# A change to a kernel

A Trainium2 kernel in Tile. Each change is traced through the code before it is run; then its result is given, and at the end why.

## The inputs

From the reference program:

~~~python
D_MODEL = 2048
BATCH = 1
SEQ = 256
DEPTH = 2
CHUNK = 64
N_A_LAYERS = DEPTH // 2
N_B_LAYERS = DEPTH - N_A_LAYERS
RWKV_HEAD = 64
RWKV_HEADS = D_MODEL // RWKV_HEAD
DECAY_LORA = 96
AAA_LORA = 96
MV_LORA = 64
GATE_LORA = 256
N_MIX = 6
LNX_EPS = 1e-5 * RWKV_HEAD
FOX_HEAD = 128
FOX_HEADS = D_MODEL // FOX_HEAD
Q_BLOCK = 128
D_FF = 4 * D_MODEL
RMS_EPS = 1e-6
kernel_name = "rwkv7_fox_yoco_hybrid"
_drawn_inputs = setup_inputs
def setup_inputs(seed: int = 0) -> dict:
    key = jax.random.key(seed)
    ks = iter(jax.random.split(key, 40))
    D = D_MODEL
    nrm = lambda shape, scale: jax.random.normal(next(ks), shape, jnp.float32) * scale
    unif = lambda shape, lo, hi: jax.random.uniform(next(ks), shape, jnp.float32, lo, hi)
    na, nb = N_A_LAYERS, N_B_LAYERS
    return {
        "x": nrm((BATCH, SEQ, D), 1.0),
        "mix_norm": 1.0 + nrm((DEPTH, D), 0.02),
        "ffn_norm": 1.0 + nrm((DEPTH, D), 0.02),
        "final_norm": 1.0 + nrm((D,), 0.02),
        "rwkv_x_mix": unif((na, N_MIX, D), 0.0, 1.0),
        "rwkv_w_rkv": nrm((na, 3, D, D), D ** -0.5),
        "rwkv_w0": unif((na, D), -6.0, -1.0),
        "rwkv_w1": nrm((na, D, DECAY_LORA), D ** -0.5),
        "rwkv_w2": nrm((na, DECAY_LORA, D), 0.5 * DECAY_LORA ** -0.5),
        "rwkv_a0": nrm((na, D), 0.1),
        "rwkv_a1": nrm((na, D, AAA_LORA), D ** -0.5),
        "rwkv_a2": nrm((na, AAA_LORA, D), AAA_LORA ** -0.5),
        "rwkv_v0": nrm((na - 1, D), 0.1),
        "rwkv_v1": nrm((na - 1, D, MV_LORA), D ** -0.5),
        "rwkv_v2": nrm((na - 1, MV_LORA, D), MV_LORA ** -0.5),
        "rwkv_g1": nrm((na, D, GATE_LORA), D ** -0.5),
        "rwkv_g2": nrm((na, GATE_LORA, D), GATE_LORA ** -0.5),
        "rwkv_k_k": 0.85 + nrm((na, D), 0.02),
        "rwkv_k_a": 1.0 + nrm((na, D), 0.02),
        "rwkv_r_k": nrm((na, RWKV_HEADS, RWKV_HEAD), 0.1),
        "rwkv_lnx_w": 1.0 + nrm((na, D), 0.02),
        "rwkv_lnx_b": nrm((na, D), 0.02),
        "rwkv_w_o": nrm((na, D, D), D ** -0.5),
        "kv_norm": 1.0 + nrm((D,), 0.02),
        "w_kvf": nrm((D, 2 * D + FOX_HEADS), D ** -0.5),
        "b_f": nrm((FOX_HEADS,), 0.1),
        "fox_w_q": nrm((nb, D, D), D ** -0.5),
        "fox_w_o": nrm((nb, D, D), D ** -0.5),
        "mlp_w_up": nrm((DEPTH, D, D_FF), D ** -0.5),
        "mlp_w_down": nrm((DEPTH, D_FF, D), D_FF ** -0.5),
    }
def setup_inputs(seed=0):
    import zlib
    import numpy as np
    out = dict(_drawn_inputs(seed))
    spreads = {}
    factors = {'final_norm': 25.468,
     'rwkv_w1': 4.344,
     'rwkv_w2': 4.286,
     'rwkv_k_k': 17.761,
     'rwkv_k_a': 4.313,
     'rwkv_lnx_w': 5.174,
     'rwkv_lnx_b': 4.873,
     'kv_norm': 16.942,
     'b_f': 2.721,
     'ffn_norm': 2.735}
    for name, (base, spread) in spreads.items():
        noise = np.random.default_rng([zlib.crc32(name.encode()), seed]).standard_normal(out[name].shape)
        drawn = base * np.exp(spread * noise) if base else spread * noise
        out[name] = __import__('jax').numpy.asarray(drawn.astype(out[name].dtype))
    for name, factor in factors.items():
        out[name] = (out[name] * factor).astype(out[name].dtype)
    return out
~~~

## The kernel

This version passes the check below. Parts that the changes do not touch are left out, as marked.

~~~python
import math
from collections import deque
from contextlib import ExitStack
import numpy as np
import concourse.bass as bass
import concourse.tile as tile
from concourse import mybir
from concourse._compat import with_exitstack
F32 = mybir.dt.float32
F32R = mybir.dt.float32r
F16 = mybir.dt.float16
AF = mybir.ActivationFunctionType
ALU = mybir.AluOpType
PSUM = bass.MemoryType.PSUM
DRAM = bass.MemoryType.DRAM
P = 128
T = 256
D = 2048
KT = D // P
FF = 4 * D
CH = 64
NCH = T // CH
NPAIR = D // P
HEADS = 16
LN_EPS = 1e-5 * 64
RMS_EPS = 1e-6
CDEC = math.exp(-0.5)
NEG = -1.0e30
WK, WSP = 2, 4
WARM = 16
VEC = ["mix0", "mix1", "ffn0", "ffn1", "fin", "kvn", "xm0", "xm1", "xm2", "xm3", "xm4", "xm5",
       "w0", "a0", "kk", "ka", "rk", "lnw", "lnb"]
VIX = {n: i for i, n in enumerate(VEC)}
C32 = {"ident": 128, "mle": 64, "mlt": 64, "nmlt": 64, "onesbd": 128, "scan": 256, "causal": 128}
C16 = {"ib0t": 64, "ids": 64, "ib0": 64, "ib1": 64, "ib2": 64, "ib3": 64, "ib4": 64, "ib5": 64}
def _offsets(d):
    o, r = 0, {}
    for k, n in d.items():
        r[k] = (o, n)
        o += n
    return r, o
C32_OFF, C32_N = _offsets(C32)
C16_OFF, C16_N = _offsets(C16)
def shape_constants():
# ... lines 45 to 53 left out
    c["scan"] = np.tile((np.arange(T) % CH != 0)[None, :], (P, 1))
# ... lines 55 to 68 left out
ENG = {
# ... lines 70 to 73 left out
MIX = {
# ... lines 75 to 77 left out
STREAMS_A = (["first", "ln", "h", "la", "lw", "mk"] + [n for u in range(8) for n in (f"gk{u}", f"prep{u}")] + ["lg", "gate"]
             + ["mr"] + [f"gr{u}" for u in range(8)] + ["mv"] + [f"gv{g}" for g in G4] + [f"inv{u}" for u in range(8)])
STREAMS_B = [f"rec{u}" for u in range(8)] + ["wo2", "wo3", "wo0", "wo1", "xl0", "xl1"] + [f"wt{g}" for g in G4]
ORDER_A = STREAMS_A
ORDER_B = STREAMS_B
class Tape:
    def __init__(self):
        self.ops = None
    def record(self, gen):
        self.ops, self.step = [], 0
        for _ in gen:
            self.step += 1
        ops, self.ops = self.ops, None
        return ops
class Tap:
    def __init__(self, tape, eng, letter):
        self._t, self._e, self._l = tape, eng, letter
    def __getattr__(self, name):
        f = getattr(self._e, name)
        def call(*a, **k):
            if self._t.ops is None:
                return f(*a, **k)
            self._t.ops.append((self._l, self._t.step, f, a, k))
        return call
def emit(stream, op):
    return op[2](*op[3], **op[4])
@with_exitstack
def trunk_kernel(ctx: ExitStack, tc: tile.TileContext, xin, vecs, bfv, c32, c16, w_rkv, w1, w2, a1, a2, g1, g2,
# ... lines 106 to 109 left out
    PE, S, V, G, Q = (Tap(tape, e, n) for e, n in ((nc.tensor, "P"), (nc.scalar, "S"), (nc.vector, "V"),
                                                   (nc.gpsimd, "G"), (nc.sync, "Q")))
    mm = PE.matmul
    act = S.activation
    dma = ldma = sdma = Q.dma_start
    cpool = ctx.enter_context(tc.tile_pool(name="const", bufs=1))
    wraw = ctx.enter_context(tc.tile_pool(name="wraw", bufs=4))
    wsp = ctx.enter_context(tc.tile_pool(name="wsp", bufs=5))
    big = ctx.enter_context(tc.tile_pool(name="big", bufs=1))
    psm = ctx.enter_context(tc.tile_pool(name="psm", bufs=4, space=PSUM))
    pss = ctx.enter_context(tc.tile_pool(name="pss", bufs=4, space=PSUM))
    dpool = ctx.enter_context(tc.tile_pool(name="scratch", bufs=1, space=DRAM))
    opA = big.tile([P, KT, 2, T], F32R, name="opA")
    opB = big.tile([P, KT, 2, T], F32R, name="opB")
    opAH, opAL, opBH, opBL = opA[:, :, 0, :], opA[:, :, 1, :], opB[:, :, 0, :], opB[:, :, 1, :]
    xT = big.tile([P, KT, T], F32, name="xT")
    xsrc = xin.rearrange("(k p) t -> p k t", p=P)
    XG = ((0, 4), (4, 8), (8, 12), (12, 14), (14, 16))
    for k0, k1 in XG:
        dma(xT[:, k0:k1, :], xsrc[:, k0:k1, :])
    vec = cpool.tile([P, len(VEC) * KT], F32, name="vec")
    dma(vec, vecs)
    k32 = cpool.tile([P, C32_N], F32, name="k32")
    dma(k32, c32)
    k16 = cpool.tile([P, C16_N], F16, name="k16")
    dma(k16, c16)
    bf = cpool.tile([HEADS, 1], F32, name="bf")
    dma(bf, bfv)
    ones = cpool.tile([P, P], F32, name="ones")
    G.memset(ones, 1.0)
    eps_r = cpool.tile([P, 1], F32, name="eps_r")
    G.memset(eps_r, RMS_EPS)
    eps_l = cpool.tile([P, 1], F32, name="eps_l")
    G.memset(eps_l, LN_EPS)
    negv = cpool.tile([P, 2 * KT], F32, name="negv")
    def C(n):
        o, m = (C32_OFF[n] if n in C32_OFF else C16_OFF[n])
        return (k32 if n in C32_OFF else k16)[:, o:o + m]
    def vcol(n, k):
        i = VIX[n] * KT + k
        return vec[:, i:i + 1]
    def cp(n, o, i):
        if ENG[n] == "S":
            S.copy(o, i)
        else:
            (V if ENG[n] == "V" else G).tensor_copy(o, i)
    def tt(n, o, a, b, op):
        (V if ENG[n] == "V" else G).tensor_tensor(o, a, b, op=op)
    def side(name):
        return pss.tile([P, 512], F32, tag="side", name=name)
    def bcast(ap, n):
        return ap[:, None, :].to_broadcast([ap.shape[0], n, ap.shape[1]])
    def load_split(src, p, nk, n, per=1, wraw=wraw, wsp=wsp):
        raw = wraw.tile([p, nk, n], F32, tag="wr", name="wr")
        if callable(src):
            src(raw)
        else:
            dma(raw, src)
        hl = []
        for k in range(0, nk, per):
            h = wsp.tile([p, per, n], F32R, tag="wh", name="wh")
            S.copy(h, raw[:, k:k + per, :])
            lo = wsp.tile([p, per, n], F32R, tag="wl", name="wl")
            V.tensor_tensor(lo, raw[:, k:k + per, :], h.bitcast(F32), op=ALU.subtract)
            hl += [(h[:, i, :], lo[:, i, :]) for i in range(per)]
        return hl
    def mm3(ps, wh, wl, xh, xl, first, last, bank_first=True):
        mm(ps, wh, xh, start=first and bank_first, stop=False, skip_group_check=True)
        mm(ps, wh, xl, start=False, stop=False, skip_group_check=True)
        mm(ps, wl, xh, start=False, stop=last, skip_group_check=True)
    def by_pair(w, k0, col):
        def load(raw):
            for q in range(2):
                dma(raw[q * CH:(q + 1) * CH], w[(k0 + q) * P:(k0 + q + 1) * P, col:col + 512]
                    .rearrange("(h v) n -> v h n", h=2))
        return load
    def gemm_steps(w, col, xh, xl, evac, ks=None, ps=None, ready=None, pairs=False):
        ks = list(range(KT)) if ks is None else list(ks)
        if ps is None:
            ps = []
        fresh = not ps
        if fresh:
            ps += [psm.tile([P, 2, T], F32, tag="mm", name="mm") for _ in range(2)]
        for k0 in ks[::2]:
            hl = load_split(by_pair(w, k0, col) if pairs else
                            w[k0 * P:(k0 + 2) * P, col:col + 512].rearrange("(k p) n -> p k n", p=P), P, 2, 512)
            for kk in range(2):
                k = k0 + kk
                assert ready is None or ready(k)
                h, lo = hl[kk]
                for m in range(4):
                    mm3(ps[m // 2][:, m % 2, :], h[:, m * P:(m + 1) * P], lo[:, m * P:(m + 1) * P],
                        xh[:, k, :], xl[:, k, :], k == ks[0] and fresh, k == KT - 1, m % 2 == 0)
                yield
        if evac is not None:
            for b in range(2):
                evac(b, ps[b])
    wide = {"n": 1}
    def wide_sums(w, col, x, wpools, per=2):
        wide["n"] += 1
        ps = [(psm if wide["n"] % 2 else pss).tile([P, 512], F32, tag="mm" if wide["n"] % 2 else "side", name="mmw")
              for _ in range(4)]
        for k0 in range(0, KT, WK):
# ... lines 213 to 225 left out
    def halves_sum(t, ps):
        for j in range(2):
            S.copy(t[:, j, :], ps[j][:, T:2 * T])
            V.tensor_tensor(t[:, j, :], ps[j][:, 0:T], t[:, j, :], op=ALU.add)
    def narrow_steps(w, col, x, evac, ks=None, ps=None, ready=None):
        ks = list(range(KT)) if ks is None else list(ks)
        ps = [] if ps is None else ps
        if not ps:
            ps += [psm.tile([P, 512], F32, tag="mm", name="mmn") for _ in range(2)]
        for k0 in ks[::4]:
# ... lines 236 to 248 left out
    def gemm_wide(w, col, x, name, pool, wpools, evac):
        ps = wide_sums(w, col, x, wpools)
        for b in range(2):
            t = pool.tile([P, 2, T], F32, tag=name, name=name, bufs=3)
            for j in range(2):
                S.copy(t[:, j, :], ps[2 * b + j][:, T:2 * T])
                V.tensor_tensor(t[:, j, :], ps[2 * b + j][:, 0:T], t[:, j, :], op=ALU.add)
            evac(b, t)
    def gemm_group(*args, **kw):
        for _ in gemm_steps(*args, **kw):
            pass
    all_ops = {}
    def record(names):
        for n in names:
            all_ops[n] = tape.record(streams[n])
            continue
            last = None
            for op in []:
                if op[0] != "P" or op[:2] != last:
                    rec.setdefault(n + op[0], deque()).append([])
                rec[n + op[0]][-1].append(op)
                last = op[:2]
    last = {}
    def replay(order):
        for n in order:
            for op in all_ops[n]:
                last[op[0]] = emit(n, op)
    def merge(*parts):
        live = [[g, n, 0] for g, n in parts]
        while live:
            s = min(live, key=lambda e: e[2] / e[1])
            try:
                next(s[0])
                s[2] += 1
            except StopIteration:
                live.remove(s)
    def chain(*gens):
        for g in gens:
            yield from g
    class Norm:
        def __init__(self, pool, name):
            self.pool, self.name = pool, name
            self.acc = pool.tile([P, 2, T], F32, tag="nacc", name="nacc")
            self.first, self.tail = True, []
        def add(self, kp, last=False):
            xs = xT[:, 2 * kp:2 * kp + 2, :]
            if last:
                self.tail.append(self.pool.tile([P, 2, T], F32, tag="nsq", name="nsq"))
# ... lines 297 to 303 left out
            else:
                sq = self.pool.tile([P, 2, T], F32, tag="nsq", name="nsq")
                act(sq, xs, AF.Square)
                G.tensor_tensor(self.acc, self.acc, sq, op=ALU.add)
        def ln(self):
            ps = side("nps")[:, 0:T]
            parts = [self.acc[:, 0, :], self.acc[:, 1, :]]
            parts += [t[:, j, :] for t in self.tail for j in range(2)]
            for j, t in enumerate(parts):
                mm(ps, ones, t, start=j == 0, stop=j == len(parts) - 1)
            self.l = self.pool.tile([P, T], F32, tag="nln", name="nln")
            act(self.l, ps, AF.Ln, bias=eps_r, scale=1.0 / D)
        def power(self, e, tag, scale=None):
            r = self.pool.tile([P, T], F32, tag=tag, name=tag)
            act(r, self.l, AF.Exp, scale=e)
            if scale is not None:
                V.tensor_scalar(r, r, scale, None, op0=ALU.mult)
            return r
    def operand(gain, kp, oh, ol):
        for k in (2 * kp, 2 * kp + 1):
            act(oh[:, k, :], xT[:, k, :], AF.Copy, scale=vcol(gain, k))
            V.scalar_tensor_tensor(ol[:, k, :], xT[:, k, :], vcol(gain, k), oh[:, k, :].bitcast(F32),
                                   op0=ALU.mult, op1=ALU.subtract)
    def split(src, oh, ol, gp=False):
        S.copy(oh, src)
        (G if gp else V).tensor_tensor(ol, src, oh.bitcast(F32), op=ALU.subtract)
    def mlp(layer, norm, pool, wpools, a, b, final):
        wide["n"] = 1
        y = pool.tile([P, 2, D], F32, tag="y", name="y", bufs=1)
        late = []
        def down_group(c, g):
            pool_, tag = ((pss, "side"), (psm, "mm"))[g // 2]
            ps = [pool_.tile([P, 512], F32, tag=tag, name="mmd") for _ in range(2)]
# ... lines 337 to 356 left out
        def finish(g):
            for j in range(2):
                kp = 2 * g + j
                tp = side("ytp").rearrange("p (k t) -> p k t", k=2)
                for kk in range(2):
                    for i in range(2):
                        n = (2 * kp + kk) * P
                        PE.transpose(tp[:, kk, i * P:(i + 1) * P], y[:, i, n:n + P], C("ident"))
                xs = xT[:, 2 * kp:2 * kp + 2, :]
                V.tensor_tensor(xs, tp, xs, op=ALU.add)
                final(kp)
        for c in range(FF // D):
            for g in range(4):
                def up_evac(i, t, g=g):
                    act(t, t, AF.Relu)
                    s = pool.tile([P, 2, T], F32, tag="ms", name="ms", bufs=3)
                    G.tensor_tensor(s, t, t, op=ALU.mult)
                    k = 4 * g + 2 * i
                    split(s, b[:, k:k + 2, 0, :], b[:, k:k + 2, 1, :])
# ... lines 376 to 379 left out
                if c == 0 and g == 3:
# ... lines 381 to 383 left out
                    rc = pool.tile([P, 2], F32, tag="rc", name="rc", bufs=1)
# ... lines 385 to 390 left out
    HA, HB = H = slice(0, 64), slice(64, 128)
    OWN, SWAP = 0, 1
    U = NPAIR // 2
    def scratch(name, w=2 * T):
        return dpool.tile([U, P, w], F32, name=name)
    s_r, s_g, s_k2, s_e3, s_at, s_b, s_k, s_y, s_zk, s_p = (
        scratch(f"s_{n}") for n in ("r", "g", "k2", "e3", "at", "b", "k", "y", "zk", "p"))
    s_v = scratch("v")
    WC = cpool.tile([P, NPAIR, NCH], F32, name="WC")
    def fl(t):
        return t.rearrange("p a b -> p (a b)") if len(t.shape) == 3 else t.rearrange("p a b c -> p (a b c)")
    def c3(t):
        return t.rearrange("p (c t) -> p c t", c=NCH)
    def c8(t):
        if len(t.shape) == 3:
            return t.rearrange("p q (c t) -> p (q c) t", c=NCH)
        return t.rearrange("p q c t -> p (q c) t")
    evpool = ctx.enter_context(tc.tile_pool(name="evac", bufs=2))
    def evac_copy(t, b, ps):
        cp(f"ev{b}", t, ps)
    def spill_evac(dst, g):
        def ev(b, ps):
            t = evpool.tile([P, 2, T], F32, tag="ev", name="ev")
            evac_copy(t, b, ps)
            sdma(dst[2 * g + b], fl(t))
        return ev
    ipctx, ppctx = ExitStack(), ExitStack()
    ip = ipctx.enter_context(tc.tile_pool(name="inv", bufs=1, reuse_waits="tile"))
    pp = ppctx.enter_context(tc.tile_pool(name="proj", bufs=1, reuse_waits="tile"))
    hT = pp.tile([P, KT, T + 1], F32, name="hT")
    dT = xT
    lnp = cpool.tile([P, 2, KT], F32, name="lnp")
    onesr = cpool.tile([P, P], F32R, name="onesr")
    def ln_steps():
        V.tensor_copy(onesr, C("onesbd"))
        V.tensor_scalar(negv[:, 0:KT], vec[:, VIX["w0"] * KT:VIX["w0"] * KT + KT], -1.0, None, op0=ALU.mult)
        V.tensor_scalar(negv[:, KT:2 * KT], vec[:, VIX["a0"] * KT:VIX["a0"] * KT + KT], -1.0, None, op0=ALU.mult)
        assert VIX["lnb"] == VIX["lnw"] + 1
        cols = vec[:, VIX["lnw"] * KT:(VIX["lnb"] + 1) * KT].rearrange("p (w u q) -> p q w u", w=2, q=2)
        for h in range(2):
            ps = side(f"lnp{h}")[:, 0:KT].rearrange("p (w u) -> p w u", w=2)
            for q in range(2):
                mm(ps[H[q]], C("ident")[H[h], H[h]], cols[H[h], q], start=True, stop=True, skip_group_check=True)
            V.tensor_copy(lnp.rearrange("p w (u h) -> p h w u", h=2)[:, h], ps)
        yield
    gh = pp.tile([P, 2, T], F32, name="gh")
    rs = gh[:, 0, :]
    def first_steps():
        G.memset(hT[:, :, 0:1], 0.0)
        warm = side("warm")
        for i in range(12):
            mm(warm[:, 0:P], ones, ones, start=True, stop=True)
        ps = side("hps")[:, 0:T]
        n = 0
        for i, (k0, k1) in enumerate(XG):
# ... lines 446 to 456 left out
        for i in range(WARM):
            mm(warm[:, 0:P], ones, ones, start=True, stop=True)
        act(rs, ps, AF.Ln, bias=eps_r, scale=1.0 / D)
        act(rs, rs, AF.Exp, scale=-0.5)
    mixed = {"h": 0, 0: 0, 1: 0, 2: 0}
    def on(n):
        return lambda k: k % MIX[n][0] < MIX[n][1]
    def h_d(k):
        V.scalar_tensor_tensor(hT[:, k, 1:], xT[:, k, :], vcol("mix0", k), rs, op0=ALU.mult, op1=ALU.mult)
        (V if k < 2 else G).tensor_tensor(dT[:, k, :], hT[:, k, 0:T], hT[:, k, 1:], op=ALU.subtract)
    def h_steps():
        for k in range(KT):
            h_d(k)
            mixed["h"] = k + 1
            yield
    def mix(n, k, fast):
        assert k < mixed["h"]
        xs = pp.tile([P, T], F32, tag="xs", name="xs", bufs=3)
        if fast:
            V.scalar_tensor_tensor(xs, dT[:, k, :], vcol(f"xm{n}", k), hT[:, k, 1:], op0=ALU.mult, op1=ALU.add)
        else:
            act(xs, dT[:, k, :], AF.Copy, scale=vcol(f"xm{n}", k))
            G.tensor_tensor(xs, xs, hT[:, k, 1:], op=ALU.add)
        return xs
    def mix_steps(n, oh, ol, fast):
        for k in range(KT):
            split(mix(n, k, fast(k)), oh[:, k, :], ol[:, k, :], ENG["mixl"] == "G")
            mixed[n] = k + 1
            yield
    def lora_in(n, w, rank, nk, fast, done):
        nm = (rank + P - 1) // P
        ps = side("lps").rearrange("p (m t) -> p m t", m=2)
        for k0 in range(0, KT, nk):
            raw = wraw.tile([P, nk, rank], F32, tag="wr", name="wr")
# ... lines 491 to 500 left out
    def sigmoid_tail(o, e):
        act(e, e, AF.Ln, bias=ones[0:e.shape[0], 0:1])
        act(o, e, AF.Exp, scale=-1.0)
    th = pp.tile([96, T], F32, name="th")
    ah = pp.tile([96, T], F32, name="ah")
    def w_done(ps):
        act(th, ps[0:96, 0, :], AF.Exp, scale=-2.0)
        sigmoid_tail(th, th)
        V.tensor_scalar(th, th, 2.0, -1.0, op0=ALU.mult, op1=ALU.add)
    def a_done(ps):
        S.copy(ah, ps[0:96, 0, :])
    def g_done(ps):
        act(gh, ps, AF.Exp, scale=-1.0)
        sigmoid_tail(gh, gh)
    def gate_steps():
        for g in range(4):
            raw = wraw.tile([P, 2, 512], F32, tag="wr", name="wr")
            dma(raw, g2[:, 512 * g:512 * g + 512].rearrange("(k p) n -> p k n", p=P))
            ev = spill_evac(s_g, g)
            for b in range(2):
                ps = psm.tile([P, 2, T], F32, tag="mm", name="mmg")
# ... lines 522 to 528 left out
    def head_sum(name, pool, x):
        h = pool.tile([P, 2 * T], F32R, tag="hsh", name="hsh", bufs=1)
        lo = pool.tile([P, 2 * T], F32R, tag="hsl", name="hsl", bufs=1)
        cp(name + "h", h, fl(x))
        tt(name + "l", lo, fl(x), h.bitcast(F32), ALU.subtract)
        ps = side(name)
        mm(ps, onesr, h, start=True, stop=False)
        mm(ps, onesr, lo, start=False, stop=True)
        return ps
    kraw = {}
    def k_evac(u):
        def ev(ps):
            kraw[u] = pp.tile([P, 2, T], F32, tag="kr", name="kr", bufs=4)
            halves_sum(kraw[u], ps)
        return ev
    def r_evac(u):
        def ev(ps):
            t = evpool.tile([P, 2, T], F32, tag="ev", name="ev")
            halves_sum(t, ps)
            sdma(s_r[u], fl(t))
        return ev
    wa = {}
    finished = set()
    def prep_steps(u):
        p0 = 2 * u
        if u % 2 == 0:
            g = u // 2
            for n, w in (("w", w2), ("a", a2)):
                wa[n] = pp.tile([96, 512], F32, tag=f"{n}2", name=f"{n}2", bufs=1)
                dma(wa[n], w[:, 512 * g:512 * g + 512])
        def tmp(tag, bufs=1):
            return pp.tile([P, 2, T], F32, tag=tag, name=tag, bufs=bufs)
# ... lines 561 to 569 left out
        for w, x, bias, dst in ((wa["w"], th, 0, cs), (wa["a"], ah, KT, a)):
# ... lines 571 to 580 left out
        act(sq, sq, AF.Exp, scale=-0.5)
# ... lines 582 to 585 left out
        e1 = pp.tile([P, 2 * NCH, CH], F32, tag="ke", name="ke")
        act(e1, c8(cs), AF.Exp, scale=-CDEC)
# ... lines 588 to 590 left out
        act(e2, cs, AF.Exp, scale=CDEC)
        k2 = tmp("kk2")
        for q in range(2):
            V.tensor_scalar(k2[:, q, :], a[:, q, :], -1.0, vcol("ka", p0 + q), op0=ALU.add, op1=ALU.mult)
        V.scalar_tensor_tensor(k2, k2, 1.0, kr, op0=ALU.add, op1=ALU.mult)
        sdma(s_k2[u], fl(k2))
        yield
        at = sq
# ... lines 599 to 608 left out
    PREP = 6
    def inv_steps(u):
        def t16(tag, bufs=2):
            return ip.tile([P, 8, CH], F16, tag=tag, name=tag, bufs=bufs)
        def prods(*jobs):
            ps = [side(j[0]).rearrange("p (c t) -> p c t", t=CH) for j in jobs]
            for c in range(8):
                for f in range(len(jobs[0][1])):
                    for j, (_, factors, si, so) in enumerate(jobs):
                        lhs, rhs = factors[f]
                        for h in range(2):
                            a, o = H[h ^ si], H[h ^ so]
                            mm(ps[j][o, c, :], lhs[a, c, :], rhs[a, c, :] if len(rhs.shape) == 3 else rhs[a],
                               start=f == 0, stop=f == len(factors) - 1, skip_group_check=True)
            return ps
        AT = ip.tile([P, 8, CH], F32, tag="AT", name="AT")
        Bi, Ki = (ip.tile([P, 8, CH], F32, tag=n, name=n) for n in ("Bi", "Ki"))
        ldma(AT.rearrange("p c t -> p (c t)"), s_at[u])
        for t, src in ((Bi, s_b), (Ki, s_k)):
# ... lines 628 to 636 left out
        cn = ip.tile([P, 8, CH], F32, tag="cn", name="cn", bufs=2)
        V.tensor_tensor(cn, gb, bcast(C("nmlt"), 8), op=ALU.mult)
        yield
        zk = ip.tile([P, 8, CH], F32, tag="zk", name="zk")
# ... lines 641 to 647 left out
        ps, = prods(("i0", ((chh, C("ids")),), OWN, OWN))
# ... lines 649 to 652 left out
        for s in range(1, 6):
# ... lines 654 to 659 left out
            X, Y = t16("X"), t16("Y")
# ... lines 661 to 663 left out
        ps, = prods(("i4", ((chh, X), (cl, X)), OWN, OWN))
# ... lines 665 to 667 left out
        ps, = prods(("i5", ((t1, Y),), OWN, OWN))
        Yf = ip.tile([P, 8, CH], F32, tag="cn", name="Yf", bufs=2)
        V.tensor_tensor(Yf, Y, ps, op=ALU.add)
        sdma(s_y[u], Yf.rearrange("p c t -> p (c t)"))
        yield
    INV = 17
    def gk(g):
        return narrow_steps(w_rkv[1], 256 * g, opB, k_evac(g), ready=lambda k: k < mixed[1])
    def gr(g):
        return narrow_steps(w_rkv[0], 256 * g, opA, r_evac(g), ready=lambda k: k < mixed[0])
    def gv(g):
        ps = [psm.tile([P, 512], F32, tag="mm", name="mmv") for _ in range(2)]
        for k0 in range(0, KT, 2):
# ... lines 681 to 691 left out
        for i in range(2):
            t = evpool.tile([P, 2, T], F32, tag="ev", name="ev")
# ... lines 694 to 700 left out
    streams, rec = {"first": first_steps(), "ln": ln_steps(), "h": h_steps(), "mk": mix_steps(1, opBH, opBL, on("k")), "mr": mix_steps(0, opAH, opAL, on("r")),
                    "mv": mix_steps(2, opBH, opBL, on("v")), "lw": lora_in(3, w1, 96, 8, on("w"), w_done),
                    "la": lora_in(4, a1, 96, 8, on("a"), a_done), "lg": lora_in(5, g1, 256, 4, on("g"), g_done),
                    "gate": gate_steps()}, {}
# ... lines 705 to 713 left out
    rp = rpctx.enter_context(tc.tile_pool(name="rec", bufs=2, reuse_waits="tile"))
    def rec_steps(u):
        p0 = 2 * u
        half = xT[:, 8 * (u % 2):8 * (u % 2) + 8, :].rearrange("p k t -> p (k t)")
        seg = half.rearrange("p (s n) -> p s n", s=4)
        R8, dg = seg[:, 0:2].rearrange("p h (c t) -> p h c t", t=CH), seg[:, 2].rearrange("p (c t) -> p c t", t=CH)
        Yf = seg[:, 3].rearrange("p (q c n) -> p q c n", q=2, c=NCH)
        RA = rp.tile([P, 2, 2, NCH, CH], F32, tag="RA", name="RA", bufs=2)
        L2 = rp.tile([P, 2, NCH, 2, 2 * CH], F32, tag="L2", name="L2", bufs=2)
        Tt = rp.tile([P, 2, NCH, 2, CH], F32, tag="Tt", name="Tt", bufs=2)
        def ld(tag, s, bufs=1):
            t = rp.tile([P, 2, T], F32, tag=tag, name=tag, bufs=bufs)
            ldma(fl(t), s[u])
            return t
        b8, k8 = c8(ld("b", s_b)), c8(ld("k", s_k))
        r, e3, k2 = ld("r", s_r), ld("e3", s_e3), ld("k2", s_k2)
        for h in range(2):
            own, other = H[h], H[1 - h]
            ldma(RA[own, h].rearrange("p q c n -> p (q c n)"), s_at[u, own])
            ldma(RA[other, h].rearrange("p q c n -> p (q c n)"), s_zk[u, other])
            ldma(Tt[other, h].rearrange("p c q n -> p (c q n)"), s_v[u, other])
        ldma(seg[:, 3], s_y[u])
        Vt = rp.tile([P, NCH, P], F32, tag="Vt", name="Vt", bufs=1)
        for h in range(2):
            ldma(Vt[H[h]].rearrange("p c n -> p (c n)"), s_v[u, H[1 - h]])
        gt = rp.tile([P, 2, T], F32, tag="gt", name="gt", bufs=1)
        for q in range(2):
            ldma(gt[H[q]], s_g[u].rearrange("(h v) (q t) -> q v h t", h=2, q=2)[q])
        for h in range(2):
            G.memset(Tt[H[h], h, 0], 0.0)
            if u < 2:
                G.memset(R8[H[1 - h], h], 0.0)
        yield
        for h in range(2):
            tt("ra", R8[H[h], h], c8(r)[H[h]], c8(e3)[H[h]], ALU.mult)
        tt("dg", dg, bcast(C("ids"), 8), WC[:, p0:p0 + 2, :].rearrange("p q c -> p (q c)")[:, :, None]
           .to_broadcast([P, 8, CH]), ALU.mult)
        yield
        for q in range(2):
            banks = [side(f"g2{h}").rearrange("p (x c t) -> p x c t", x=2, c=NCH) for h in range(2)]
            for c in range(NCH):
                n = slice((NCH * q + c) * CH, (NCH * q + c + 1) * CH)
                for x, src in ((0, b8), (1, k8)):
                    for h in range(2):
                        mm(banks[h][H[h ^ x], :, c, :], src[H[h], NCH * q + c, :], seg[H[h], h:3:2 - h, n], start=True, stop=True,
                           skip_group_check=True)
            for h in range(2):
                d, m = slice(h * CH, (h + 1) * CH), slice((1 - h) * CH, (2 - h) * CH)
                V.tensor_tensor(L2[:, q, :, h, m], banks[h][:, 0], bcast(C("mle"), NCH), op=ALU.mult)
                cp("bt", L2[:, q, :, h, d], banks[h][:, 1])
            yield
        tt("rk", fl(k2), fl(k2), fl(r), ALU.mult)
        bp = [side(f"bs{h}")[:, 0:T] for h in range(2)]
        for q in range(2):
            for h in range(2):
                mm(bp[h][H[q]], vcol("rk", p0 + q)[H[h]].to_broadcast([CH, CH]), k2[H[h], q, :], start=True,
                   stop=True, skip_group_check=True)
        vb = rp.tile([P, 2, T], F32, tag="vb", name="vb", bufs=2)
        for h in range(2):
            S.copy(vb[:, h, :], bp[h])
        yield
        def turned(name, src):
            ps = side(name).rearrange("p (h c t) -> p h c t", h=2, c=NCH)
            for c in range(NCH):
                PE.transpose(ps[:, :, c, :], src(c), C("ident"))
            return ps.rearrange("p h c t -> p h (c t)")
        V.tensor_tensor(vb, turned("vT", lambda c: Vt[:, c, :]), vb, op=ALU.mult)
        yield
        yt = rp.tile([P, NCH, 2, CH], F32, tag="yt", name="yt", bufs=1)
        for c in range(NCH):
            zt = rp.tile([P, 2, CH], F32, tag="zt", name="zt", bufs=2)
            bank = side("zyus").rearrange("p (x q n) -> p x q n", x=4, q=2)
            zp, up = bank[:, 0], bank[:, 1]
            for q in range(2):
                for h in range(2):
                    mm(bank[H[1 - h], 2 + h, q, :], R8[:, h, 4 * q + c, :], Tt[:, h, c, q, :], start=q == 0, stop=True,
                       skip_group_check=True)
            for q in range(2):
                for h in range(2):
                    mm(zp[H[h], q, :], RA[:, h, q, c, :], Tt[:, h, c, q, :], start=False, stop=True,
                       skip_group_check=True)
            if c < NCH - 1:
                sw = rp.tile([P, 2, 2, CH], F32, tag="sw", name="sw", bufs=1)
                tt("sw", sw, Tt[:, :, c], WC[:, p0:p0 + 2, c][:, None, :, None].to_broadcast([P, 2, 2, CH]), ALU.mult)
            cp("zt", zt, zp)
            yield
            for q in range(2):
                for h in range(2):
                    mm(up[H[h], q, :], Yf[H[h], q, c, :], zt[H[h], q, :], start=False, stop=True,
                       skip_group_check=True)
            cp("ua", Tt[HA, 0, c], up[HA])
            cp("ub", Tt[HB, 1, c], up[HB])
            yield
            for q in range(2):
                for h in range(2):
                    for o in (1 - h, h)[:1 + (c < NCH - 1)]:
                        mm(bank[H[o], 2 + h, q, :], L2[:, q, c, h, o * CH:(o + 1) * CH], Tt[:, h, c, q, :], start=False,
                           stop=True, skip_group_check=True)
            for h in range(2):
                if c < NCH - 1:
                    V.tensor_tensor(Tt[H[h], h, c + 1], bank[H[h], 2 + h], sw[H[h], h], op=ALU.add)
            for h in range(2):
                S.copy(yt[H[1 - h], c], bank[H[1 - h], 2 + h])
            yield
        y3 = yt.rearrange("p c q v -> p (c q) v")
        st = rp.tile([P, 8], F32, tag="st", name="st")
        V.tensor_reduce(st, y3, axis=mybir.AxisListType.X, op=ALU.add)
        V.tensor_scalar(st, st, 1.0 / 64, None, op0=ALU.mult)
        tt("ctr", y3, y3, st[:, :, None].to_broadcast([P, 8, CH]), ALU.subtract)
        sq = rp.tile([P, 8, CH], F32, tag="ysq", name="ysq", bufs=1)
        act(sq, y3, AF.Square)
        var = rp.tile([P, 8], F32, tag="var", name="var")
        V.tensor_reduce(var, sq, axis=mybir.AxisListType.X, op=ALU.add)
        yield
        act(var, var, AF.Ln, bias=eps_l, scale=1.0 / 64)
        act(var, var, AF.Exp, scale=-0.5)
        tt("yn", y3, y3, var[:, :, None].to_broadcast([P, 8, CH]), ALU.mult)
        yield
        yp = turned("yT", lambda c: yt[:, c].rearrange("p q v -> p (q v)"))
        y = rp.tile([P, 2, T], F32, tag="ysq", name="y", bufs=1)
        for h in range(2):
            act(y[:, h, :], yp[:, 1 - h, :], AF.Identity, scale=lnp[:, 0, p0 + h:p0 + h + 1],
                bias=lnp[:, 1, p0 + h:p0 + h + 1])
        V.tensor_tensor(fl(y), fl(y), fl(vb), op=ALU.add)
        yield
        tt("ygt", fl(y), fl(y), fl(gt), ALU.mult)
        split(y, opAH[:, p0:p0 + 2, :], opAL[:, p0:p0 + 2, :])
        yield
    def x_steps(i):
        for k in range(8 * i, 8 * i + 8, 4):
            ldma(xT[:, k:k + 4, :], xsrc[:, k:k + 4, :])
        yield
    def wt_steps(g):
        if g >= 2:
            for b in range(2):
                kp = 2 * g + b
                part = evpool.tile([P, 2, T], F32, tag="ev", name="part")
                ldma(fl(part), s_p[kp])
                xs = xT[:, 2 * kp:2 * kp + 2, :]
                G.tensor_tensor(xs, xs, part, op=ALU.add)
            yield
        def ev(b, ps):
            kp = 2 * g + b
            xs = xT[:, 2 * kp:2 * kp + 2, :]
            V.tensor_tensor(xs, ps, xs, op=ALU.add)
            operand("ffn0", kp, opBH, opBL)
        yield from gemm_steps(w_o, 512 * g, opAH, opAL, ev, range(12, 16), po[g] if g < 2 else None, pairs=True)
    po = [[], []]
    for u in range(U):
        streams[f"rec{u}"] = rec_steps(u)
    for i in range(2):
        streams[f"wo{i}"] = gemm_steps(w_o, 512 * i, opAH, opAL, None, range(0, 12), po[i], pairs=True)
        streams[f"wo{2 + i}"] = gemm_steps(w_o, 1024 + 512 * i, opAH, opAL, spill_evac(s_p, 2 + i), range(0, 12), pairs=True)
        streams[f"xl{i}"] = x_steps(i)
    for g in G4:
        streams[f"wt{g}"] = wt_steps(g)
    record(STREAMS_B)
    replay(ORDER_B)
    assert not any(rec.values())
    rpctx.close()
    ipctx.close()
    npool = ctx.enter_context(tc.tile_pool(name="norm", bufs=2, reuse_waits="tile"))
    norm = Norm(npool, "n0")
    norm2 = Norm(npool, "n1")
    def after0(kp):
        norm2.add(kp)
        operand("kvn", kp, opBH, opBL)
    with ExitStack() as behind, tc.tile_pool(name="msp0", bufs=WSP, reuse_waits="tile") as ms, \
            tc.tile_pool(name="mlp0", bufs=2, reuse_waits="tile") as mp:
# ... lines 883 to 887 left out
    s_c = dpool.tile([HEADS, T], F32, name="s_c")
    norm3 = Norm(npool, "n2")
    with tc.tile_pool(name="fox", bufs=2, reuse_waits="tile") as fp:
        kT = fp.tile([P, HEADS, T], F32, name="kT", bufs=1)
        vS = fp.tile([P, 2, HEADS, P], F32, name="vS", bufs=1)
        cT = fp.tile([P, 2, HEADS], F32, name="cT", bufs=1)
        def scaled(g):
            for m in (4 * g, 4 * g + 2):
                V.tensor_tensor(kT[:, m:m + 2, :], kT[:, m:m + 2, :], bcast(rkv, 2), op=ALU.mult)
        wide["n"] = 0
        for g in range(4):
# ... lines 899 to 903 left out
            if g == 2:
                norm2.ln()
                rkv = norm2.power(-0.5, "nr1")
                raw = wraw.tile([P, KT, HEADS], F32, tag="wr", name="wr")
                dma(raw, w_kvf[:, 2 * D:2 * D + HEADS].rearrange("(k p) n -> p k n", p=P))
                wg = fp.tile([P, KT, 2, HEADS], F32R, name="wg", bufs=1)
# ... lines 910 to 915 left out
                zs = fp.tile([2 * HEADS, 2 * T], F32, name="zs", bufs=1)
# ... lines 917 to 920 left out
        sel = fp.tile([2 * HEADS, HEADS], F32, name="sel", bufs=1)
        V.tensor_tensor(sel, C("ident")[0:2 * HEADS, 0:HEADS], C("ident")[0:2 * HEADS, HEADS:2 * HEADS], op=ALU.add)
# ... lines 923 to 925 left out
        z = fp.tile([HEADS, T], F32, name="z", bufs=1)
        za = fp.tile([HEADS, T], F32, name="za", bufs=1)
        V.tensor_tensor(z, zp, rkv[0:HEADS, :], op=ALU.mult)
        V.tensor_scalar(z, z, bf, None, op0=ALU.add)
        V.tensor_scalar(za, z, -1.0, None, op0=ALU.mult)
        V.tensor_tensor(za, z, za, op=ALU.max)
        act(za, za, AF.Exp, scale=-1.0)
        act(za, za, AF.Ln, bias=ones[0:HEADS, 0:1])
        V.scalar_tensor_tensor(z, z, 0.0, za, op0=ALU.min, op1=ALU.subtract)
        V.memset(za, 1.0)
        cum = fp.tile([HEADS, T], F32, name="cum", bufs=1)
        V.tensor_tensor_scan(cum, za, z, 0.0, op0=ALU.mult, op1=ALU.add)
# ... lines 938 to 943 left out
        rT = fp.tile([P, 2], F32, name="rT", bufs=1)
# ... lines 945 to 948 left out
        for g in range(4):
            ps = [psm.tile([P, 512], F32, tag="mm", name="mmv") for _ in range(2)]
# ... lines 951 to 966 left out
        def head_steps(h):
            qT = qs[h // 2][:, h % 2, :]
            csb = fp.tile([P, 3 * P], F32, tag="csb", name="csb", bufs=3)
# ... lines 970 to 976 left out
            lg = fp.tile([P, 3 * P], F32, tag="lg", name="lg", bufs=2)
            st = fp.tile([P, 8], F32, tag="fst", name="fst", bufs=4)
# ... lines 979 to 995 left out
            pt = fp.tile([P, 3 * P], F32, tag="pt", name="pt", bufs=2)
# ... lines 997 to 1001 left out
            o = fp.tile([P, T], F32, tag="o", name="o", bufs=2)
# ... lines 1003 to 1006 left out
        def q_group(g):
            def q_ev(ps):
                qT = fp.tile([P, 2, T], F32, tag="qT", name="qT", bufs=5)
                for j in range(2):
                    S.copy(qT[:, j, :], ps[j][:, T:2 * T])
                    V.tensor_tensor(qT[:, j, :], ps[j][:, 0:T], qT[:, j, :], op=ALU.add)
                V.tensor_tensor(qT, qT, bcast(rq, 2), op=ALU.mult)
                qs[g] = qT
            return narrow_steps(fox_q, 256 * g, opA, q_ev)
        def heads(g):
            live = [head_steps(4 * g + j) for j in range(4)]
            for t in range(4 + 2 * 3):
                for j in range(4):
                    if 0 <= t - 2 * j < 4:
                        next(live[j])
                yield
        po = [[], []]
# ... lines 1024 to 1029 left out
            def fo_evac(ps, kp=g):
                for j in range(2):
                    for i in range(2):
                        xs = xT[:, 2 * kp + j, :]
                        V.tensor_tensor(xs, ps[j][:, i * T:(i + 1) * T], xs, op=ALU.add)
                norm3.add(kp)
                operand("ffn1", kp, opAH, opAL)
# ... lines 1037 to 1041 left out
    with tc.tile_pool(name="msp1", bufs=WSP, reuse_waits="tile") as ms, \
            tc.tile_pool(name="mlp1", bufs=2, reuse_waits="tile") as mp:
        def after1(kp):
            norm4.add(kp, kp >= KT // 2 - 2)
            if kp == KT // 2 - 2:
                return
            for k in range(2 * kp if kp < KT // 2 - 1 else 2 * kp - 2, 2 * kp + 2):
                act(xT[:, k, :], xT[:, k, :], AF.Copy, scale=vcol("fin", k))
        mlp(1, norm3, mp, (wraw, ms), opA, opB, after1)
        norm4.ln()
        rp = side("rf")[:, 0:T]
        act(rp, norm4.l, AF.Exp, scale=-0.5)
# ... lines 1054 to 1060 left out
def prepare(inputs):
    a = {k: np.asarray(v) for k, v in inputs.items()}
    def cols(v):
        return np.ascontiguousarray(np.asarray(v, np.float32).reshape(KT, P).T)
    rows = [a["mix_norm"][0], a["mix_norm"][1], a["ffn_norm"][0], a["ffn_norm"][1], a["final_norm"], a["kv_norm"]]
# ... lines 1066 to 1089 left out
def build(nc, arrays):
    args = []
    for name, v in arrays.items():
        args.append(nc.dram_tensor(f"in_{name}_dram", v.shape, mybir.dt.from_np(v.dtype), kind="ExternalInput").ap())
    args.append(nc.dram_tensor("out_0_dram", (D, T), F32, kind="ExternalOutput").ap())
    with tile.TileContext(nc) as tc:
        trunk_kernel(tc, *args)
def kernel(**inputs):
    import concourse.bacc as _bacc
    from concourse.bass_utils import run_bass_kernel_spmd as _run
    arrays = prepare(inputs)
    nc = _bacc.Bacc("TRN2", target_bir_lowering=False, num_devices=1)
    build(nc, arrays)
    r = _run(nc, [{f"in_{k}_dram": v for k, v in arrays.items()}], core_ids=[0])
    return np.ascontiguousarray(r.results[0]["out_0_dram"].T)[None]
~~~

## The check

Each version is built for the chip and then run in the instruction-level simulator with its race detector on. The run must end, and the outputs must be finite and agree with the reference within bounds. A version can fail by a data race, a semaphore race, a deadlock, NaN or inf, wrong values, a read of memory that it has not written, or a refusal by the build. The simulator fills memory that was never written with NaN and refuses most reads of bytes that still belong to an earlier tile. Tile gives a tile its slot at its first write; tiles of one tag take their slots in the order in which the code first writes them, while other ready work may be reordered; a deadlock over slots is found when the kernel is built.

## Change 1, to the kernel above

~~~diff
--- before.py
+++ after.py
@@ -177,13 +177,7 @@
         mm(ps, wh, xh, start=first and bank_first, stop=False, skip_group_check=True)
         mm(ps, wh, xl, start=False, stop=False, skip_group_check=True)
         mm(ps, wl, xh, start=False, stop=last, skip_group_check=True)
-    def by_pair(w, k0, col):
-        def load(raw):
-            for q in range(2):
-                dma(raw[q * CH:(q + 1) * CH], w[(k0 + q) * P:(k0 + q + 1) * P, col:col + 512]
-                    .rearrange("(h v) n -> v h n", h=2))
-        return load
-    def gemm_steps(w, col, xh, xl, evac, ks=None, ps=None, ready=None, pairs=False):
+    def gemm_steps(w, col, xh, xl, evac, ks=None, ps=None, ready=None):
         ks = list(range(KT)) if ks is None else list(ks)
         if ps is None:
             ps = []
@@ -191,8 +185,7 @@
         if fresh:
             ps += [psm.tile([P, 2, T], F32, tag="mm", name="mm") for _ in range(2)]
         for k0 in ks[::2]:
-            hl = load_split(by_pair(w, k0, col) if pairs else
-                            w[k0 * P:(k0 + 2) * P, col:col + 512].rearrange("(k p) n -> p k n", p=P), P, 2, 512)
+            hl = load_split(w[k0 * P:(k0 + 2) * P, col:col + 512].rearrange("(k p) n -> p k n", p=P), P, 2, 512)
             for kk in range(2):
                 k = k0 + kk
                 assert ready is None or ready(k)
@@ -419,19 +412,11 @@
     pp = ppctx.enter_context(tc.tile_pool(name="proj", bufs=1, reuse_waits="tile"))
     hT = pp.tile([P, KT, T + 1], F32, name="hT")
     dT = xT
-    lnp = cpool.tile([P, 2, KT], F32, name="lnp")
     onesr = cpool.tile([P, P], F32R, name="onesr")
     def ln_steps():
         V.tensor_copy(onesr, C("onesbd"))
         V.tensor_scalar(negv[:, 0:KT], vec[:, VIX["w0"] * KT:VIX["w0"] * KT + KT], -1.0, None, op0=ALU.mult)
         V.tensor_scalar(negv[:, KT:2 * KT], vec[:, VIX["a0"] * KT:VIX["a0"] * KT + KT], -1.0, None, op0=ALU.mult)
-        assert VIX["lnb"] == VIX["lnw"] + 1
-        cols = vec[:, VIX["lnw"] * KT:(VIX["lnb"] + 1) * KT].rearrange("p (w u q) -> p q w u", w=2, q=2)
-        for h in range(2):
-            ps = side(f"lnp{h}")[:, 0:KT].rearrange("p (w u) -> p w u", w=2)
-            for q in range(2):
-                mm(ps[H[q]], C("ident")[H[h], H[h]], cols[H[h], q], start=True, stop=True, skip_group_check=True)
-            V.tensor_copy(lnp.rearrange("p w (u h) -> p h w u", h=2)[:, h], ps)
         yield
     gh = pp.tile([P, 2, T], F32, name="gh")
     rs = gh[:, 0, :]
@@ -441,7 +426,6 @@
         for i in range(12):
             mm(warm[:, 0:P], ones, ones, start=True, stop=True)
         ps = side("hps")[:, 0:T]
-        n = 0
         for i, (k0, k1) in enumerate(XG):
             sq = hT[:, k0:k1, 1:]
             if i % 2 == 0:
@@ -733,12 +717,11 @@
             ldma(RA[other, h].rearrange("p q c n -> p (q c n)"), s_zk[u, other])
             ldma(Tt[other, h].rearrange("p c q n -> p (c q n)"), s_v[u, other])
         ldma(seg[:, 3], s_y[u])
-        Vt = rp.tile([P, NCH, P], F32, tag="Vt", name="Vt", bufs=1)
-        for h in range(2):
-            ldma(Vt[H[h]].rearrange("p c n -> p (c n)"), s_v[u, H[1 - h]])
-        gt = rp.tile([P, 2, T], F32, tag="gt", name="gt", bufs=1)
+        Vt = rp.tile([P, NCH, 2, CH], F32, tag="Vt", name="Vt", bufs=2)
         for q in range(2):
-            ldma(gt[H[q]], s_g[u].rearrange("(h v) (q t) -> q v h t", h=2, q=2)[q])
+            for h in range(2):
+                ldma(Vt[H[q], :, h, :], s_v[u, H[1 - h]].rearrange("t (c q n) -> t c q n", c=NCH, q=2)[:, :, q, :])
+        gt = ld("gt", s_g)
         for h in range(2):
             G.memset(Tt[H[h], h, 0], 0.0)
             if u < 2:
@@ -763,30 +746,28 @@
                 cp("bt", L2[:, q, :, h, d], banks[h][:, 1])
             yield
         tt("rk", fl(k2), fl(k2), fl(r), ALU.mult)
-        bp = [side(f"bs{h}")[:, 0:T] for h in range(2)]
-        for q in range(2):
-            for h in range(2):
-                mm(bp[h][H[q]], vcol("rk", p0 + q)[H[h]].to_broadcast([CH, CH]), k2[H[h], q, :], start=True,
-                   stop=True, skip_group_check=True)
-        vb = rp.tile([P, 2, T], F32, tag="vb", name="vb", bufs=2)
+        bp = [side(f"bs{h}")[:, 0:NCH] for h in range(2)]
+        for c in range(NCH):
+            for q in range(2):
+                for h in range(2):
+                    mm(bp[h][H[q], c:c + 1], k2[H[h], q, c * CH:(c + 1) * CH], vcol("rk", p0 + q)[H[h]], start=True,
+                       stop=True, skip_group_check=True)
         for h in range(2):
-            S.copy(vb[:, h, :], bp[h])
+            V.tensor_tensor(Vt[:, :, h], Vt[:, :, h], bp[h][:, :, None].to_broadcast([P, NCH, CH]), op=ALU.mult)
         yield
         def turned(name, src):
             ps = side(name).rearrange("p (h c t) -> p h c t", h=2, c=NCH)
             for c in range(NCH):
-                PE.transpose(ps[:, :, c, :], src(c), C("ident"))
+                PE.transpose(ps[:, :, c, :], src[:, c].rearrange("p h v -> p (h v)"), C("ident"))
             return ps.rearrange("p h c t -> p h (c t)")
-        V.tensor_tensor(vb, turned("vT", lambda c: Vt[:, c, :]), vb, op=ALU.mult)
-        yield
         yt = rp.tile([P, NCH, 2, CH], F32, tag="yt", name="yt", bufs=1)
         for c in range(NCH):
             zt = rp.tile([P, 2, CH], F32, tag="zt", name="zt", bufs=2)
             bank = side("zyus").rearrange("p (x q n) -> p x q n", x=4, q=2)
             zp, up = bank[:, 0], bank[:, 1]
-            for q in range(2):
-                for h in range(2):
-                    mm(bank[H[1 - h], 2 + h, q, :], R8[:, h, 4 * q + c, :], Tt[:, h, c, q, :], start=q == 0, stop=True,
+            for h in range(2):
+                for q in range(2):
+                    mm(bank[H[q], 3 - q, h, :], R8[:, h, 4 * q + c, :], Tt[:, h, c, q, :], start=h == 0, stop=True,
                        skip_group_check=True)
             for q in range(2):
                 for h in range(2):
@@ -804,16 +785,20 @@
             cp("ua", Tt[HA, 0, c], up[HA])
             cp("ub", Tt[HB, 1, c], up[HB])
             yield
-            for q in range(2):
-                for h in range(2):
-                    for o in (1 - h, h)[:1 + (c < NCH - 1)]:
-                        mm(bank[H[o], 2 + h, q, :], L2[:, q, c, h, o * CH:(o + 1) * CH], Tt[:, h, c, q, :], start=False,
+            if c < NCH - 1:
+                for q in range(2):
+                    for h in range(2):
+                        mm(bank[H[h], 2 + h, q, :], L2[:, q, c, h, h * CH:(h + 1) * CH], Tt[:, h, c, q, :], start=False,
                            stop=True, skip_group_check=True)
+            for h in range(2):
+                for q in range(2):
+                    mm(bank[H[q], 3 - q, h, :], L2[:, q, c, h, (1 - h) * CH:(2 - h) * CH], Tt[:, h, c, q, :],
+                       start=False, stop=True, skip_group_check=True)
             for h in range(2):
                 if c < NCH - 1:
                     V.tensor_tensor(Tt[H[h], h, c + 1], bank[H[h], 2 + h], sw[H[h], h], op=ALU.add)
-            for h in range(2):
-                S.copy(yt[H[1 - h], c], bank[H[1 - h], 2 + h])
+            for q in range(2):
+                S.copy(yt[H[q], c], bank[H[q], 3 - q])
             yield
         y3 = yt.rearrange("p c q v -> p (c q) v")
         st = rp.tile([P, 8], F32, tag="st", name="st")
@@ -829,12 +814,11 @@
         act(var, var, AF.Exp, scale=-0.5)
         tt("yn", y3, y3, var[:, :, None].to_broadcast([P, 8, CH]), ALU.mult)
         yield
-        yp = turned("yT", lambda c: yt[:, c].rearrange("p q v -> p (q v)"))
+        yp = turned("yT", yt)
         y = rp.tile([P, 2, T], F32, tag="ysq", name="y", bufs=1)
-        for h in range(2):
-            act(y[:, h, :], yp[:, 1 - h, :], AF.Identity, scale=lnp[:, 0, p0 + h:p0 + h + 1],
-                bias=lnp[:, 1, p0 + h:p0 + h + 1])
-        V.tensor_tensor(fl(y), fl(y), fl(vb), op=ALU.add)
+        for q in range(2):
+            act(y[:, q, :], yp[:, q, :], AF.Identity, scale=vcol("lnw", p0 + q), bias=vcol("lnb", p0 + q))
+        V.tensor_tensor(y, turned("vT", Vt), y, op=ALU.add)
         yield
         tt("ygt", fl(y), fl(y), fl(gt), ALU.mult)
         split(y, opAH[:, p0:p0 + 2, :], opAL[:, p0:p0 + 2, :])
@@ -857,13 +841,13 @@
             xs = xT[:, 2 * kp:2 * kp + 2, :]
             V.tensor_tensor(xs, ps, xs, op=ALU.add)
             operand("ffn0", kp, opBH, opBL)
-        yield from gemm_steps(w_o, 512 * g, opAH, opAL, ev, range(12, 16), po[g] if g < 2 else None, pairs=True)
+        yield from gemm_steps(w_o, 512 * g, opAH, opAL, ev, range(12, 16), po[g] if g < 2 else None)
     po = [[], []]
     for u in range(U):
         streams[f"rec{u}"] = rec_steps(u)
     for i in range(2):
-        streams[f"wo{i}"] = gemm_steps(w_o, 512 * i, opAH, opAL, None, range(0, 12), po[i], pairs=True)
-        streams[f"wo{2 + i}"] = gemm_steps(w_o, 1024 + 512 * i, opAH, opAL, spill_evac(s_p, 2 + i), range(0, 12), pairs=True)
+        streams[f"wo{i}"] = gemm_steps(w_o, 512 * i, opAH, opAL, None, range(0, 12), po[i])
+        streams[f"wo{2 + i}"] = gemm_steps(w_o, 1024 + 512 * i, opAH, opAL, spill_evac(s_p, 2 + i), range(0, 12))
         streams[f"xl{i}"] = x_steps(i)
     for g in G4:
         streams[f"wt{g}"] = wt_steps(g)
~~~

### Trace

1. Hunks in order.
- `by_pair` and the `pairs` flag are removed; `gemm_steps` loads `w_o` rows as plain `(k p) n` into `wr`.
- `lnp`, its matmuls and the `lnp{h}` side tiles are removed.
- `n = 0` is removed from `first_steps`.
- `Vt` becomes [P, NCH, 2, CH] with bufs=2, filled by four DMAs from `s_v`; `gt` is loaded by `ld` from `s_g`.
- Bonus sums `bp[h]` become [P, NCH] with swapped operands; `vb` is gone and `Vt` is scaled in place. `turned` takes a tile.
- In `zyus`, the output matmuls move from `bank[H[1-h], 2+h, q]` to `bank[H[q], 3-q, h]`, with `start=h == 0`; the L2 loop is split; `yt` copies follow.
- Layer norm uses `vcol("lnw"/"lnb")`; `turned("vT", Vt)` moves to the end.
- The `wo`/`wt` streams drop `pairs`.

2. Old layout of `yt`. `yt[H[1-h], c] = bank[H[1-h], 2+h]` has partitions (1-h, t) and columns (q, v). The transpose gives partitions (q, v) and column half 1-h, hence `yp[:, 1-h]`, with `lnp`, `by_pair` and the old `gt` load permuted to match. The new code aims at partitions (h, v) and k-tile p0+q.

3. New output placement. `bank[H[q], 3-q, h]`: q=0 gives partitions 0-63, slot 3; q=1 gives partitions 64-127, slot 2. State outputs `bank[H[h], 2+h, q]`: h=0 gives HA slot 2, h=1 gives HB slot 3. Do these overlap? HA uses slot 3 for output and slot 2 for state; HB uses slot 2 for output and slot 3 for state. They are disjoint.

4. Written-bits. The Trainium skill, "PSUM — Partial Sum Buffer", states that a first matmul clears the bits of the whole bank on the quadrants it writes, and that later matmuls without the flag overwrite where bits are clear.
- (h=0, q=0), start=True: clears quadrants 0-1, writes HA columns 384-447.
- (h=0, q=1), start=True: clears quadrants 2-3, writes HB columns 256-319.
- (h=1, q=0), no start: overwrites HA columns 448-511.
- (h=1, q=1), no start: overwrites HB columns 320-383.

No start clears a partial sum already written. `zp` (slot 0) and `up` (slot 1) find clear bits. State matmuls overwrite HA slot 2 and HB slot 3. The second output loop adds onto the same four regions with matching (h, q). For c=3 the state matmuls and their read are both skipped under `c < NCH - 1`.

5. Operands of those matmuls. `R8[:, h, 4q+c]`, `L2[..., (1-h)*CH:(2-h)*CH]` (old o=1-h) and `Tt[:, h, c, q]` are unchanged. All span 128 partitions, so there is one row tile; only the output column tile moves. The Trainium skill, "TensorE: Matmul & The Clock Gate", states that matmuls complete in program order. The `cp("ua")`/`cp("ub")` writes to `Tt` precede both L2 loops in the trace, and Tile derives those waits from the tile accesses. Engine reads of the bank (`cp("zt")`, the adds, `S.copy`) lie in one tile, which Tile serialises by bank.

6. `yt` and norm. `yt[H[q], c]` holds partitions (q, t), columns (h, v); both halves are written for every c. The reductions run per 64-wide group, still one head each. `src[:, c]` as `p (h v)` is contiguous [128, 128]. The transpose gives partitions (h, v) and columns (q, t) into `ps[:, :, c, :]`, so `yp[:, q, :]` is k-tile p0+q in natural channel order, h*64+v. `vcol("lnw", p0+q)` is that order, as `cols` lays vectors out `(KT, P).T`. Is h the true half of the k-tile? `vcol("rk", p0+q)[H[h]]` pairs with `k2[H[h], q]`, and the old `by_pair` read rows `(k0+q)*P + (h v)` into `raw[q*CH+v, h]`. Both confirm channel (p0+q)*128 + h*64 + v. Old `lnp[(q,v), w, 2u+h]` took `cols[H[h], q]`, the same element.

7. `Vt` load. `Tt[other, h]` is loaded from `s_v[u, other]` as `(c q n)`, so head h sits in `s_v[u, H[1-h]]` with rows t and columns (c, q, n). The new source `[:, :, q, :]` is [64, 4, 64] with 256-byte runs. The destination `Vt[H[q], :, h, :]` is [64, 4, 64], partitions from dim 0 only. The four (q, h) DMAs name disjoint elements and cover the tile. The result is partitions (q, t), columns (c, h, v), matching `yt`. The writer in `gv` is partly left out; the source rows are those the old load read.

8. Bonus. `mm(bp[h][H[q], c:c+1], k2[H[h], q, c*64:...], rk[H[h]])` has K=64, M=64 tokens, N=1, with both operands starting on partition 64h. The output is sum over v of rk·k2·r for token t of chunk c, at partition (q, t). Row tile h writes its own tile `bs{h}`, so different row tiles never share a bank. Every matmul has start=True; that clears bits, not data, and nothing accumulates, so columns 0..3 survive. All 128×4 elements are written before the read. Is a one-column fp32 moving operand legal? The Trainium skill gives only an upper limit of 512; the operands are plain F32, 4-byte aligned, and the output is one fp32 word per partition. This remains a small build risk.
`V.tensor_tensor(Vt[:, :, h], Vt[:, :, h], bp[h]...)` has shape [128, 4, 64], one PSUM input, exactly in place, broadcast over v. Index (q, t, c) matches.

9. Final add. `turned("vT", Vt)` gives [(h, v), q, (c t)], the same as `y[:, q, :]`. `V.tensor_tensor(y, psum, y)` takes one PSUM input and all shapes are [128, 2, 256]. It follows the `act` writes through the tile `y`. `y` takes tag `ysq` (bufs=1) at its first write, after the `var` reduce releases `sq`; that reduce depends on nothing later.

10. `gt`. `spill_evac` stores `s_g[2g+b]` as `fl(t)`; the old load read it as rows `(h v)` and columns `(q t)`. A plain load gives [(h, v), q, t], matching `y`. The tag is "gt" with bufs=1 as before. `opA[:, p0+q]` is then natural, and the plain `w_o` load pairs `hl[kk]` with `xh[:, k0+kk]`.

11. Slots and space. Side tiles in a step run bs0, bs1, zyus×4, yT, vT. `bs{h}` are released by the `Vt` multiply. yT is released by the acts, vT by the add, so at most two are needed together out of 4 slots. `Vt` is held to the end of step u; step u+2's load waits only on step u's vT transposes, which need nothing issued later on the DMA queue. In SBUF `vb` (2×2 KiB) goes, `Vt` grows by 2 KiB and `lnp` goes, so the total shrinks.

12. Removed `n = 0`. Lines 446 to 456 are left out. The diff context shows the loop testing `i % 2`, not `n`; whether a later line uses `n` cannot be seen. The removed `lnp` block has no remaining reader.

13. Weighing. No fault is found: layouts of `yt`, `Vt`, `gt`, the norm vectors and `w_o` agree. The riskiest new access is the start=False write to `bank[H[q], 3-q, 1]`, closed by `start=h == 0` clearing both partition halves first. Residual risks are the N=1 matmul at build and the unseen use of `n`. The version is expected to pass.

Verdict before the run: it passes the check (chance of passing: 85 in 100).

### Result

The version passed the check.

## Why change 1 passed

A near version failed with a data race:

~~~text
PsumBankConflict: PSUM bank conflict (core 0): PE WRITE(bs_6969) and the earlier PE WRITE(bs_6969) both use PSUM bank 5, partitions 0-31, and nothing orders them: the earlier instruction is PE instruction #6745 and engine PE is only synchronized with PE instructions through #6727. PSUM collision: two Tensor Engine matmuls from different row tiles (stationary operands at SBUF partitions 0 and 64, tiling mode 64x64) write the same PSUM bank quadrant (partitions 0-63 and 0-63) without ordering. The PE array runs different row tiles of one tiling mode concurrently; on trn2 this is NRT error 1004 (PSUM_COLLISION) at 4 or more fp32 columns per matmul and silently wrong sums at 1-2 columns.
[cut]
~~~

From that version to this one:

~~~diff
--- before.py
+++ after.py
@@ -747,11 +747,12 @@
             yield
         tt("rk", fl(k2), fl(k2), fl(r), ALU.mult)
-        bp = side("bs")[:, 0:8].rearrange("p (c h) -> p c h", h=2)
+        bp = [side(f"bs{h}")[:, 0:NCH] for h in range(2)]
         for c in range(NCH):
             for q in range(2):
                 for h in range(2):
-                    mm(bp[H[q], c, h:h + 1], k2[H[h], q, c * CH:(c + 1) * CH], vcol("rk", p0 + q)[H[h]], start=True,
+                    mm(bp[h][H[q], c:c + 1], k2[H[h], q, c * CH:(c + 1) * CH], vcol("rk", p0 + q)[H[h]], start=True,
                        stop=True, skip_group_check=True)
-        V.tensor_tensor(Vt, Vt, bp[:, :, :, None].to_broadcast([P, NCH, 2, CH]), op=ALU.mult)
+        for h in range(2):
+            V.tensor_tensor(Vt[:, :, h], Vt[:, :, h], bp[h][:, :, None].to_broadcast([P, NCH, CH]), op=ALU.mult)
         yield
         def turned(name, src):
~~~

The weakest place is the new bonus block. `mm(bp[h][H[q], c:c + 1], k2[H[h], q, ...], ...)` takes its stationary operand from partition 0 (h=0) or 64 (h=1), while the output partitions follow q. For one q, two row tiles therefore write the same partitions back to back.

The Trainium skill, "PSUM — Partial Sum Buffer", states that writes from different row tiles of one tiling mode into one bank and quadrant collide: error 1004 at 4 or more fp32 columns, silently wrong sums at 1-2. The message states the same rule.

`bp = [side(f"bs{h}")[:, 0:NCH] for h in range(2)]` keeps it right: each row tile has its own tile, both live until the `Vt` multiply, so they hold different banks. The original kernel was protected by the same two `bs{h}` tiles.

The near version used one `side("bs")` and wrote `bp[H[q], c, h:h + 1]`. Its message names two PE writes of `bs_6969` in bank 5, stationary operands at partitions 0 and 64, both on partitions 0-63: likely q=0, h=0 and h=1. These matmuls have one column, so the chip would give wrong sums without an error (not run).

The moved `zyus` outputs read all 128 partitions, one row tile, and `start=h == 0` clears the bits of each partition half once, before anything accumulates.

The trace in hindsight. Step 8 closed the real risk: "Row tile h writes its own tile `bs{h}`". Step 13 ranked the `zyus` write above it; the near version broke at `bs`.

Step 11 is false in "Side tiles in a step run bs0, bs1, zyus×4, yT, vT": four `g2{h}` tiles (two per q) come first, 12 tiles rather than 8. The bound of two at once still holds.

Steps 7 and 10 leaned on the left-out writers in `gv` and `gate_steps`, step 12 on left-out `first_steps` lines. The pass settles that the build accepts the one-column matmul and that removing `n = 0` is harmless; chip behaviour is not run.

To carry over. When a matmul loop is rewritten so that the stationary operand's partition half and the output's partition half follow different indices, check that matmuls from different row tiles of one tiling mode writing the same partitions, with nothing ordering them, land in separate PSUM tiles; disjoint columns of one bank are not enough.
